# A change to a kernel

A Trainium2 kernel in raw Bass. Each change is traced through the code before it is run; then its result is given, and at the end why.

## The inputs

From the reference program:

~~~python
D_MODEL = 1024
BATCH = 1
SEQ = 256
DEPTH = 2
CHUNK = 64
PLE_DIM = 256
RMS_EPS = 1e-6
LRU_WIDTH = D_MODEL // 2
LRU_BLOCKS = 8
LRU_BLOCK = LRU_WIDTH // LRU_BLOCKS
CONV_WIDTH = 4
LRU_C = 8.0
ATT_HEADS = 8
ATT_HEAD_DIM = 64
ATT_WIDTH = ATT_HEADS * ATT_HEAD_DIM
IDX_HEADS = 8
IDX_DIM = 64
MAX_TOP_K = 256
Q_BLOCK = 128
N_BUCKETS = 32
MAX_DISTANCE = 128
EV_SPLIT = (LRU_WIDTH, LRU_WIDTH, ATT_WIDTH, ATT_WIDTH, ATT_WIDTH, IDX_HEADS * IDX_DIM, IDX_DIM, IDX_HEADS)
EV_IN = LRU_WIDTH * 2 + ATT_WIDTH * 3 + IDX_HEADS * IDX_DIM + IDX_DIM + IDX_HEADS
EV_OUT = LRU_WIDTH + ATT_WIDTH
RET_HEADS = 8
RET_QK_DIM = D_MODEL // RET_HEADS
RET_V_DIM = 2 * D_MODEL // RET_HEADS
RET_QK_WIDTH = RET_HEADS * RET_QK_DIM
RET_V_WIDTH = RET_HEADS * RET_V_DIM
OD_SPLIT = (RET_QK_WIDTH, RET_QK_WIDTH, RET_V_WIDTH, RET_V_WIDTH)
OD_IN = 2 * RET_QK_WIDTH + 2 * RET_V_WIDTH
ROPE_BASE = 10000.0
GN_EPS = 1e-5
N_GROUPS = 4
EXPERTS_PER_GROUP = 8
TOP_K_EXPERTS = 2
~~~

The reference program's inputs, by name, type and shape:

~~~text
x: float32 [1, 256, 1024]
p: float32 [2, 1, 256, 256]
rel_bias: float32 [32, 8]
mix_norm_g: float32 [2, 1024]
ffn_norm_g: float32 [2, 1024]
ple_norm_g: float32 [2, 1024]
ev_w_in: float32 [1, 1024, 3144]
ev_conv_w: float32 [1, 4, 512]
ev_conv_b: float32 [1, 512]
ev_lru_wa: float32 [1, 8, 64, 64]
ev_lru_ba: float32 [1, 512]
ev_lru_wx: float32 [1, 8, 64, 64]
ev_lru_bx: float32 [1, 512]
ev_lru_lambda: float32 [1, 512]
ev_q_norm_g: float32 [1, 64]
ev_k_norm_g: float32 [1, 64]
ev_w_out: float32 [1, 1024, 1024]
od_w_in: float32 [1, 1024, 6144]
od_gn_g: float32 [1, 2048]
od_w_out: float32 [1, 2048, 1024]
moe_w_group: float32 [2, 1024, 4]
moe_w_expert: float32 [2, 1024, 32]
moe_w_gate: float32 [2, 32, 1024, 512]
moe_w_up: float32 [2, 32, 1024, 512]
moe_w_down: float32 [2, 32, 512, 1024]
ple_w_up: float32 [2, 256, 1024]
ple_w_gate: float32 [2, 1024, 1024]
~~~

## The kernel

This version passes the check below. Parts that the changes do not touch are left out, as marked.

~~~python
from contextlib import ExitStack
import concourse.bass as bass
from concourse import mybir
ALU = mybir.AluOpType
ACT = mybir.ActivationFunctionType
F32 = mybir.dt.float32
I32 = mybir.dt.int32
AX = mybir.AxisListType.X
ds = bass.ds
P = 128
D = 1024
KD = D // P
S = 256
NT = S // P
BLK = 512
SLOT = KD * BLK
RING = 6
NSLOT = 10
DEPTH = 3
SPARE = RING
EARLY = 5
TAIL = NSLOT * SLOT + 2336
NH = 8
HD = 64
CH = 64
TOPK = 64
TOP = 2
NE = 32
NG = 4
EPG = NE // NG
FF = 512
KF = FF // P
PAIRS = 2 * S
TOK = 32
UNITS = S // TOK
QUARTERS = 4
QD = D // QUARTERS
VD = 256
EPS = 1e-6
GN_EPS = 1e-5
GELU_C = 0.7978845608028654
BANKS = 8
VECS = 82
KEPT = 4 * P + PAIRS + 2 * NE + EPG + NH + VECS
REL0 = S - 1
MASK = -1.0e30
TAKEN = -3.0e38
OUTSIDE = -1.0e38
class Loads:
    def __init__(self):
        even = [("iq", 0), ("q", 1), ("xa", 2), ("k", 3), ("ga", 4), ("v", 5), ("out0", 0), ("out1", 1)]
        odd = [("gate0_0", 7), ("gate0_1", 9), ("rq0", 0), ("rq1", 1), ("rk0", 2), ("rk1", 3), ("rv0", 4), ("rv1", 5),
               ("rv2", 0), ("rv3", 1), ("rg0", 2), ("rg1", 3), ("rg2", 4), ("rg3", 5)]
        odd += [(f"rout{c}", c) for c in range(4)]
        self.plain = [even, odd, [("gate1_0", 1), ("gate1_1", 2)]]
        self.at, self.turn, used = {}, {}, [0] * (NSLOT + 1)
        for name, slot in sum(self.plain, [("up0", NSLOT), ("up1", NSLOT)]):
            used[slot] += 1
            self.at[name], self.turn[name] = slot, used[slot]
GATE, UP, DOWN = range(3)
AHEAD = (GATE, DEPTH)
EXPERT_SLOTS = [[[2, 3, 4], [5, 9, 8], [0, 7, 1]], [[4, 5, 9], [8, 7, 0], [1, 2, 3]]]
def turns(l, j):
    return (NE - 1 - j) // DEPTH + 1 if l else 0
def own_turns(l, kind, j):
    return turns(l, j) - l * ((kind, j) == (GATE, 0))
ROTATED = ("rq0", "rq1", "rk0", "rk1")
GATE_LAG, BACK_LAG = 2, 4
HEAD_STEPS = NH + BACK_LAG
def pe_jobs():
    jobs = []
    xt = lambda w: [f"{w}_{c}" for c in range(4)]
    moe = lambda l: ([f"ffnT{l}_00", f"ffnT{l}_01", f"up{l}_00", f"up{l}_01", f"ffnT{l}_10", f"ffnT{l}_11", f"route{l}_0",
                      f"route{l}_1", f"up{l}_10", f"count{l}", f"up{l}_11"] + [f"acc{l}_{q}" for q in range(QUARTERS)])
    after = lambda l: ([f"hT{l}_{t}{c}" for t in range(2) for c in range(2)]
                       + [f"gate{l}_{t}{n}" for t in range(2) for n in range(2)])
    first_tile = ["mixT1_00", "mixT1_01"]
    jobs += xt("mixT0") + ["iq0", "iq1", "ikw", "bias"]
    jobs += ["q0", "q1"] + [f"dots{t}_{c}" for t in range(NT) for c in range(4)] + ["qn0", "qn1", "xa0", "xa1"]
    jobs += ["k0", "k1", "kn0", "kn1", "ga0", "ga1"] + [f"lru{m}" for m in range(4)]
    jobs += ["v0", "v1"] + [f"logit{t}_{c}" for t in range(NT) for c in range(4)]
    jobs += [f"out_{t}{n}" for t in range(2) for n in range(2)]
    jobs += ["probT00_0", "probT00_1", "probT10_0", "probT10_1", "probT11_0", "probT11_1", "pv0", "pv1", "gain0"]
    jobs += moe(0) + after(0) + first_tile
    jobs += ["rq0_0", "rq1_0", "mixT1_10", "mixT1_11", "rq0_1", "rq1_1"]
    for i, w in enumerate(ROTATED):
# ... lines 87 to 111 left out
    bank, turn, used = {}, {}, [0] * BANKS
# ... lines 113 to 123 left out
        bank[name], turn[name] = b, used[b]
    return bank, turn
def trunk(nc, x, ple_norm_g, ev_w_in, ev_w_out, od_w_in, od_w_out, moe_w_gate, moe_w_up, moe_w_down, ple_w_up,
          ple_w_gate, l_kept, l_bias, l_index, l_lru, l_route, l_p, c_rope, c_decay, out):
    loads = Loads()
    JOBS = pe_jobs()
    assert len(set(JOBS)) == len(JOBS)
    BANK, TURN = banks_of(JOBS)
    bias_scratch = nc.dram_tensor("bias_scratch", (NH, BLK), F32).ap()
    bias_copies = nc.dram_tensor("bias_copies", (P, NH * BLK), F32).ap()
    with ExitStack() as ctx:
        def sb(name, shape, dt=F32):
            return ctx.enter_context(nc.sbuf_tensor(name, shape, dt))
        def sem(name):
            return ctx.enter_context(nc.semaphore(name))
# ... lines 139 to 143 left out
        xT = sb("xT", [P, KD, S])
# ... lines 145 to 147 left out
        ident, before, ones, headmean = (cmain[:, i * P:(i + 1) * P] for i in range(4))
# ... lines 149 to 173 left out
        ps = ctx.enter_context(nc.psum_tensor("ps", [P, BANKS, 512], F32))
        def view(off, *dims, base=arena):
            n = 1
            for d in dims:
                n *= d
            assert base is not arena or off + n <= 18720, off + n
            v = base[:, off:off + n]
            names = "abcd"[:len(dims)]
            if len(dims) == 1:
                return v
            return v.rearrange(f"p ({' '.join(names)}) -> p {' '.join(names)}", **dict(zip(names, dims)))
        xT2 = xT[:, :, :].rearrange("p k s -> p (k s)")
        def held(i, k, cols):
            return big[:, i * SLOT:i * SLOT + k * cols].rearrange("p (k n) -> p k n", k=k)
        def slot(name, k, cols):
            return held(loads.at[name], k, cols)
        R = 0
# ... lines 191 to 230 left out
        apart = view(o, NT, TOK); o += 64
        share = view(o, NT, TOK); o += 64
        o = NSLOT * SLOT - RING * SLOT + BLK
        th = view(o, 2, P); o += 256
        hid = view(o, P // KF, KF); o += 128
        hidT = view(o, KF, TOK); o += 128
        shareT = view(o, S); o += 256
        yb = view(o, QD); o += 256
        landed = [sem(f"landed{i}") for i in range(NSLOT + 1)]
        weights_landed = [[sem(f"{w}_landed{j}") for w in ("gate", "up", "down")] for j in range(DEPTH)]
        spare_landed = sem("spare_landed")
        block_read = sem("block_read")
        bank_full = [sem(f"bank_full{i}") for i in range(BANKS)]
        bank_free = [sem(f"bank_free{i}") for i in range(BANKS)]
        h_loaded = [sem(f"h_loaded{t}") for t in range(NT)]
        const_loaded, table_loaded, pT_loaded = sem("const_loaded"), sem("table_loaded"), sem("pT_loaded")
        bias_stored, bias_copied, bias_loaded = sem("bias_stored"), sem("bias_copied"), sem("bias_loaded")
        ikw_loaded = sem("ikw_loaded")
# ... lines 249 to 270 left out
        h_ready = sem("h_ready")
# ... lines 272 to 290 left out
        def bank(name):
            return ps[:, BANK[name], :]
        def full(eng, name):
            eng.wait_ge(bank_full[BANK[name]], TURN[name])
        def emptied(name, ins):
            ins.then_inc(bank_free[BANK[name]], 1)
        def taken(eng, name):
            eng.wait_ge(bank_free[BANK[name]], TURN[name])
        def units(l, e):
            return UNITS * (NE * l + 1) + e * UNITS
        def pick_units(l, e):
            return UNITS * (NE + 1) * l + e * UNITS
        def done(l, e):
            return UNITS * NE * l + e * UNITS
        class Steps:
            def __init__(self, eng, sem):
                self.eng, self.sem, self.n = eng, sem, 0
            def __call__(self, ins):
                self.n += 1
                ins.then_inc(self.sem, 1)
            def sync(self):
                self.eng.wait_ge(self.sem, self.n)
        def bc(ap, axis, shape):
            return ap.unsqueeze(axis).to_broadcast(shape)
        even = ev_w_in[0].rearrange("(k p) n -> p k n", p=P)
        oddw = od_w_in[0].rearrange("(k p) n -> p k n", p=P)
        COL = {"xa": 0, "ga": 512, "q": 1024, "k": 1536, "v": 2048, "iq": 2560}
        eg = [moe_w_gate[l].rearrange("e (p k) n -> p e k n", p=P) for l in range(2)]
        eu = [moe_w_up[l].rearrange("e (p k) n -> p e k n", p=P) for l in range(2)]
        ed = [moe_w_down[l].rearrange("e (p k) n -> p e k n", p=P) for l in range(2)]
        RELEASE = {"iq": "iq1", "q": "q1", "xa": "xa1", "k": "k1", "ga": "ga1", "v": "v1", "out1": "out_11",
# ... lines 322 to 326 left out
        BLOCK_READ = {"out0": 1, "rout0": 2, "rout1": 3, "rout2": 4}
        block = ctx.enter_context(nc.Block())
        @block.sync
        def _(sync):
# ... lines 331 to 348 left out
            def read_by(name):
                if name in BLOCK_READ:
                    sync.wait_ge(block_read, BLOCK_READ[name])
                else:
                    full(sync, RELEASE[name])
            def expert_read(l, kind, e):
                sync.wait_ge(y_full if kind == DOWN else gu_full, units(l, e) + UNITS)
            def slot_free(i):
                if i in holder:
                    how, *what = holder[i]
                    how(*what)
            def plain(name):
                i = loads.at[name]
                slot_free(i)
                dst, src = source(name)
                sync.dma_start(dst, src).then_inc(landed[i], 16)
                holder[i] = read_by, name
            def expert(l, kind, e, j):
                w = (eg, eu, ed)[kind][l]
                dst = held(EXPERT_SLOTS[l][j][kind], *((KF, D) if kind == DOWN else (KD, BLK)))
                sync.dma_start(dst.unsqueeze(1), w[:, ds(e, 1), :, :]).then_inc(weights_landed[j][kind], 16)
            def arena_free(l):
                if l:
                    full(sync, "yT3_1")
                else:
                    taken(sync, "logit1_3")
            for t in range(NT):
                sync.dma_start(h[:, t, :], x[0, t * P:(t + 1) * P, :]).then_inc(h_loaded[t], 16)
# ... lines 377 to 391 left out
            for l in range(2):
                for name, _ in loads.plain[l][RING * (1 - l):]:
                    plain(name)
                for e in range(DEPTH):
                    for kind in range(3):
# ... lines 397 to 400 left out
                        if i < RING:
                            slot_free(i)
                        elif i == RING + 1 and l == 0:
                            full(sync, "pv1")
                        expert(l, kind, e, e)
                if l:
                    full(sync, "rout_11")
                else:
                    full(sync, "pv1")
                sync.dma_start(held(SPARE, KD, BLK), eg[l][:, AHEAD[1], :, :]).then_inc(spare_landed, 16)
                for e in range(DEPTH, DEPTH + 2):
                    for kind in range(3):
                        if (kind, e) != AHEAD:
                            expert_read(l, kind, e - DEPTH)
                            expert(l, kind, e, e % DEPTH)
                with sync.Fori(0, (NE - DEPTH - 2) // DEPTH) as it:
                    for j in range(DEPTH):
                        for kind in range(3):
                            e = it * DEPTH + 2 + j
                            expert_read(l, kind, e)
                            expert(l, kind, e + DEPTH, (2 + j) % DEPTH)
                for e in range(NE - DEPTH, NE):
                    for kind in range(3):
                        holder[EXPERT_SLOTS[l][e % DEPTH][kind]] = expert_read, l, kind, e
            for name, _ in loads.plain[2]:
                plain(name)
            for t in range(NT):
                sync.wait_ge(h_ready, 5 * NT + t + 1)
                sync.dma_start(out[0, t * P:(t + 1) * P, :], h[:, t, :]).then_inc(stored, 16)
            sync.wait_ge(stored, 16 * NT)
        @block.tensor
        def _(pe):
            next_job = [0]
            def begin(name):
                j = next_job[0]
                assert JOBS[j] == name, (JOBS[j], name)
                next_job[0] += 1
                if TURN[name] > 1:
                    pe.wait_ge(bank_free[BANK[name]], TURN[name] - 1)
                return bank(name)
            def end(name, ins):
                ins.then_inc(bank_full[BANK[name]], 1)
            def arrived(name):
                pe.wait_ge(landed[loads.at[name]], 16 * loads.turn[name])
                return name
            def transposes(name, sources, base=0):
                b = begin(name)
                for i, src in enumerate(sources):
                    ins = nc.tensor.transpose(b[:, i * P:(i + 1) * P], src, ident)
                end(name, ins)
            def features(names, w, rhs):
                for half, name in enumerate(names):
                    b = begin(name)
                    for i in range(2):
                        m = 2 * half + i
                        for k in range(KD):
                            ins = nc.tensor.matmul(b[:, i * S:(i + 1) * S], w[:, k, m * P:(m + 1) * P], rhs[:, k, :],
                                                   start=k == 0, stop=k == KD - 1)
                    end(name, ins)
            def tokens(names, w, first=0):
                for t, name in enumerate(names, first):
                    b = begin(name)
                    for k in range(KD):
                        ins = nc.tensor.matmul(b, xT[:, k, t * P:(t + 1) * P], w[:, k, :], start=k == 0,
                                               stop=k == KD - 1)
                    end(name, ins)
            def rows(name, lhs, blocks, kper, tiles=range(NT)):
                part = held_rows(name, tiles, kper)
                for i, blk in enumerate(blocks):
                    part(lhs, blk, i * kper, kper * len(blocks))
            def held_rows(name, tiles=range(NT), kper=4):
                banks = {}
                def part(lhs, blk, k0, kt):
                    w = slot(arrived(blk), kper, D)
                    for t in tiles:
                        for half in range(2):
                            job = f"{name}_{t}{half}"
                            if k0 == 0:
                                banks[job] = begin(job)
                            for kk in range(kper):
                                k = k0 + kk
                                ins = nc.tensor.matmul(banks[job], lhs(k, t), w[:, kk, half * 512:(half + 1) * 512],
                                                       start=k == 0, stop=k == kt - 1)
                            if k == kt - 1:
                                end(job, ins)
                    if blk in BLOCK_READ:
                        ins.then_inc(block_read, 1)
                return part
            def gain_rows(l):
                b = begin(f"gain{l}")
                pe.wait_ge(dgain_ready, l + 1)
                for q in range(QUARTERS):
                    ins = nc.tensor.matmul(b[TOK * q:TOK * q + TOK, 0:QD], ones[:, 0:TOK], dgain[:, 2 * q:2 * q + 2, :],
                                           start=True, stop=True)
                end(f"gain{l}", ins)
            def norm_transposes(name, count, src):
                for c in range(4):
                    if c == 0:
                        pe.wait_ge(*count)
                    transposes(f"{name}_{c}", [src[:, t, k * P:(k + 1) * P] for k in (2 * c, 2 * c + 1)
                                               for t in range(NT)])
# ... lines 502 to 532 left out
            def head_means(names, srcs):
                for i, (name, src) in enumerate(zip(names, srcs)):
                    b = begin(name)
                    taken(pe, src)
                    end(name, nc.tensor.matmul(b, headmean, sq[:, i, :], start=True, stop=True))
# ... lines 538 to 588 left out
            def moe(l):
                def embed(t, half, k):
                    name = f"up{l}_{t}{half}"
                    w = slot(f"up{l}", 2, D)
                    ins = nc.tensor.matmul(bank(name) if k else begin(name), pT[:, l, k, t * P:(t + 1) * P],
                                           w[:, k, half * 512:(half + 1) * 512], start=k == 0, stop=k == 1)
                    if k:
                        end(name, ins)
                def turn_rows(t):
                    pe.wait_ge(xn_ready, NT * (2 * l + 1) + t + 1)
                    for c in range(2):
                        transposes(f"ffnT{l}_{t}{c}", [xn_t[:, t, k * P:(k + 1) * P] for k in range(4 * c, 4 * c + 4)])
                def route(t):
                    for c in range(2):
                        taken(pe, f"ffnT{l}_{t}{c}")
                    b = begin(f"route{l}_{t}")
                    for k in range(KD):
                        ins = nc.tensor.matmul(b[:, 0:NG + NE], xT[:, k, t * P:(t + 1) * P], wroute[:, l, k, :],
                                               start=k == 0, stop=k == KD - 1)
                    end(f"route{l}_{t}", ins)
                def settled(b):
                    pe.wait_ge(bank_free[b], max(TURN[j] for j in JOBS[:next_job[0]] if BANK[j] == b))
                pe.wait_ge(route_loaded, 16)
                pe.wait_ge(pT_loaded, 16)
# ... lines 613 to 623 left out
                A = assign[:, 2].rearrange("p t g e -> p t (g e)")
# ... lines 625 to 629 left out
                end(f"count{l}", nc.tensor.matmul(b[:, 96:96 + NE], before, A[:, 1, :], start=False, stop=True))
                def gather(ready, by):
                    if ready is not None:
                        pe.wait_ge(pick_ready, ready)
                    for t in range(NT):
                        for q in range(QUARTERS):
                            ins = nc.tensor.matmul(ps[TOK * q:TOK * q + TOK, 4, 0:QD], pick[:, t, :],
                                                   xn_t[:, t, q * QD:(q + 1) * QD], start=t == 0, stop=t == NT - 1)
                    ins.then_inc(picked_full, by)
                def weights(kind, n, j, e=None):
                    if (kind, e) == AHEAD:
                        pe.wait_ge(spare_landed, 16 * (l + 1))
                        return held(SPARE, KD, BLK)
                    if (kind, j) == (GATE, 0) and e != 0:
                        n = n - 1
                    pe.wait_ge(weights_landed[j][kind], 16 * own_turns(l, kind, j) + 16 + n * 16)
                    return held(EXPERT_SLOTS[l][j][kind], *((KF, D) if kind == DOWN else (KD, BLK)))
                def gate_up(n, j, by, e=None):
                    w = [weights(kind, n, j, e).rearrange("p k (b h n) -> p k h b n", b=2, h=2) for kind in (GATE, UP)]
                    for k in range(KD):
                        for i in range(4):
                            ins = nc.tensor.matmul(ps[TOK * i:TOK * i + TOK, 5, 0:2 * P].rearrange("p (b n) -> p b n", b=2),
                                                   xe[:, k, :], w[i // 2][:, k, i % 2], start=k == 0, stop=k == KD - 1)
                    ins.then_inc(gu_full, by)
                def turn_share(by):
                    for t in range(NT):
                        for q in range(QUARTERS):
                            ins = nc.tensor.matmul(ps[TOK * q:TOK * q + TOK, 6, t * P:(t + 1) * P], share[:, t, :], ident,
                                                   start=True, stop=True)
                    ins.then_inc(share_full, by)
                def down(n, j, by):
                    wd = weights(DOWN, n, j)
                    for k in range(KF):
                        for q in range(QUARTERS):
                            ins = nc.tensor.matmul(ps[TOK * q:TOK * q + TOK, 7, 0:QD], hidT[:, k, :],
                                                   wd[:, k, q * QD:(q + 1) * QD], start=k == 0, stop=k == KF - 1)
                    ins.then_inc(y_full, by)
                def combine(by, first=False):
                    for t in range(NT):
                        for q in range(QUARTERS):
                            ins = nc.tensor.matmul(ps[:, q, t * QD:(t + 1) * QD], shareT[TOK * q:TOK * q + TOK, t * P:(t + 1) * P],
                                                   yb[TOK * q:TOK * q + TOK, :], start=first and t == 0, stop=True,
                                                   skip_group_check=True)
                    ins.then_inc(combined, by)
                def step(e, n, j, peeled=None):
                    u, p = units(l, e), pick_units(l, e)
                    pe.wait_ge(xe_ready, u + UNITS)
                    gate_up(n, j, UNITS, peeled)
                    gather(p + 2 * UNITS, UNITS)
                    pe.wait_ge(share_ready, done(l, e) + UNITS)
                    turn_share(UNITS)
                    pe.wait_ge(hidT_ready, u + UNITS)
                    down(n, j, UNITS)
                    pe.wait_ge(share_taken, u + UNITS)
                    pe.wait_ge(y_taken, u + UNITS)
                    combine(UNITS, peeled == 0)
                def chunks(e, n, j, peeled=None):
                    with pe.Fori(1, UNITS + 1) as c:
                        u = units(l, e)
                        gather(pick_units(l, e) + c, 1)
                        pe.wait_ge(xe_ready, u + c)
                        gate_up(n, j, 1, peeled)
                        pe.wait_ge(share_ready, done(l, e) + c)
                        turn_share(1)
                        pe.wait_ge(hidT_ready, u + c)
                        down(n, j, 1)
                        pe.wait_ge(share_taken, u + c)
                        pe.wait_ge(y_taken, u + c)
                        combine(1)
                def experts(one):
                    for e in range(EARLY):
                        one(e, e // DEPTH, e % DEPTH, e)
                    with pe.Fori(0, (NE - EARLY) // DEPTH) as it:
                        for j in range(DEPTH):
                            one(it * DEPTH + EARLY + j, it + (EARLY + j) // DEPTH, (EARLY + j) % DEPTH)
                def after():
                    for t in range(NT):
                        pe.wait_ge(h_ready, NT * (3 * l + 1) + t + 1)
                        for c in range(2):
                            transposes(f"hT{l}_{t}{c}", [h[:, t, k * P:(k + 1) * P] for k in range(4 * c, 4 * c + 4)])
                    for t in range(NT):
                        for c in range(2):
                            taken(pe, f"hT{l}_{t}{c}")
                        part = held_rows(f"gate{l}", (t,))
                        for i in range(2):
                            part(lambda k, t: xT[:, k, t * P:(t + 1) * P], f"gate{l}_{i}", 4 * i, 8)
                            if (l, t, i) == (0, 1, 0):
                                first_rows(0)
# ... lines 718 to 746 left out
            def first_rows(t):
                pe.wait_ge(xn_ready, NT * 2 + t + 1)
                for c in range(2):
                    transposes(f"mixT1_{t}{c}", [xn_t[:, t, k * P:(k + 1) * P] for k in range(4 * c, 4 * c + 4)])
# ... lines 751 to 758 left out
            def turn_rotated(i):
                for t in range(NT):
                    n = 2 * i + t
                    pe.wait_ge(rot_ready, n + 1)
                    transposes(f"{ROTATED[i]}T_{t}", [rotd[:, n % 2, j * P:(j + 1) * P] for j in range(4)])
# ... lines 764 to 778 left out
            def out_block(c):
                for t in range(NT):
                    taken(pe, f"yT{c}_{t}")
                routs(lambda k, t: yT[k // 4][:, k % 4, t * P:(t + 1) * P], f"rout{c}", 4 * c, 16)
# ... lines 783 to 813 left out
        def _(act):
            a = Steps(act, act_step)
            sc = nc.scalar
            def load(dst, src, s):
                act.dma_start(dst, src).then_inc(s, 16)
            load(kept[:, :], l_kept, const_loaded)
            load(view(R + 3072, NH + BLK)[0:NE, :], l_bias, table_loaded)
            def norm(i, ready, tiles=range(NT)):
                for t in tiles:
                    act.wait_ge(*ready(t))
                    sc.activation(xn[:, t * D:(t + 1) * D], h[:, t, :], ACT.Square,
                                  accum_out=nrm[:, t:t + 1]).then_inc(sumsq_ready, 1)
            def copy_out(name, dst, src, scale=1.0):
                full(act, name)
                emptied(name, sc.activation(dst, src, ACT.Copy, scale=scale))
            def gained(name, g, c):
                full(act, name)
                for i in range(2):
                    ins = sc.activation(xT[:, 2 * c + i, :], bank(name)[:, i * S:(i + 1) * S], ACT.Identity,
                                        scale=g[:, 2 * c + i:2 * c + i + 1])
                emptied(name, ins)
# ... lines 835 to 851 left out
            def raw_and_square(name, which, i):
                full(act, name)
                a(sc.activation(qkT[:, which, 2 * i:2 * i + 2, :].rearrange("p m s -> p (m s)"), bank(name), ACT.Copy))
                emptied(name, sc.activation(sq[:, i, :], bank(name), ACT.Square))
# ... lines 856 to 866 left out
            def roots(first):
                for i in range(2):
                    act.wait_ge(qms_ready, first + i + 1)
                    sc.activation(rsq[:, i, :], rsq[:, i, :], ACT.Sqrt).then_inc(qstd_ready, 1)
# ... lines 871 to 914 left out
            def mixed(t):
                name = f"mixT1_{t}1"
                full(act, name)
                for i in range(4):
                    ins = sc.activation(xT[:, 4 + i, t * P:(t + 1) * P], bank(name)[:, i * P:(i + 1) * P], ACT.Identity,
                                        scale=gmix[:, 1, 4 + i:5 + i])
                emptied(name, ins)
            def moe(l):
# ... lines 923 to 930 left out
                def embedded(t, half):
                    name = f"up{l}_{t}{half}"
                    full(act, name)
                    a(sc.activation(raw[:, t, half * 512:(half + 1) * 512], bank(name), ACT.Copy))
                    emptied(name, sc.activation(bank(name), bank(name), ACT.Square,
                                                accum_out=nrm[:, 4 + 2 * t + half:5 + 2 * t + half]))
# ... lines 937 to 942 left out
                act.wait_ge(info_ready, l + 1)
                def tanh(value, by):
                    act.wait_ge(gu_full, value)
                    sc.activation(th[0:2 * TOK].rearrange("p b n -> p (b n)"), ps[0:2 * TOK, 5, 0:2 * P], ACT.Tanh,
                                  scale=0.5).then_inc(tanh_done, by)
                def take_share(value, by):
                    act.wait_ge(share_full, value)
                    sc.activation(shareT, ps[:, 6, 0:S], ACT.Copy).then_inc(share_taken, by)
                def take_y(value, by):
                    act.wait_ge(y_full, value)
                    sc.activation(yb, ps[:, 7, 0:QD], ACT.Copy).then_inc(y_taken, by)
                count = act.value_load(most[0:1, l:l + 1], min_val=0, max_val=S)
                with act.If(count < TOK + 1):
                    with act.Fori(0, NE) as e:
                        for take in (tanh, take_share, take_y):
                            take(units(l, e) + UNITS, UNITS)
                with act.Else():
                    with act.Fori(0, NE) as e:
                        with act.Fori(1, UNITS + 1) as c:
                            for take in (tanh, take_share, take_y):
                                take(units(l, e) + c, 1)
                for t in range(NT):
                    copy_out(f"hT{l}_{t}1", xT[:, 4:8, t * P:(t + 1) * P], bank(f"hT{l}_{t}1").rearrange(
                        "p (m s) -> p m s", m=4))
                for n in range(4):
                    name = f"gate{l}_{n // 2}{n % 2}"
                    if n >= 2:
                        act.wait_ge(sig_used, 4 * l + n - 1)
                    full(act, name)
                    emptied(name, sc.activation(sig[:, n % 2, :], bank(name), ACT.Tanh, scale=0.5))
                    if n == 1 and l == 0:
                        norm(2, lambda t: (h_ready, NT * 2 + t + 1), (0,))
                        mixed(0)
            moe(0)
            norm(2, lambda t: (h_ready, NT * 2 + t + 1), (1,))
            mixed(1)
            def turned_out(j):
                i, c = divmod(j, 2)
                for t in range(NT):
                    name = f"{ROTATED[j]}T_{t}"
                    copy_out(name, rkT[:, i, 4 * c:4 * c + 4, t * P:(t + 1) * P],
                             bank(name).rearrange("p (h s) -> p h s", h=4))
# ... lines 985 to 999 left out
        def _(dve):
            v = Steps(dve, dve_step)
            ve = nc.vector
            def normalise(i, t):
                dve.wait_ge(sumsq_ready, NT * i + t + 1)
                ve.tensor_scalar(nrm[:, 2 + t:3 + t], nrm[:, t:t + 1], 1.0 / D, EPS, ALU.mult,
                                 ALU.add).then_inc(ms_ready, 1)
                dve.wait_ge(rstd_ready, NT * i + t + 1)
                ve.tensor_scalar(xn[:, t * D:(t + 1) * D], h[:, t, :], nrm[:, 2 + t:3 + t], None,
                                 ALU.mult).then_inc(xn_ready, 1)
            def gained(name, g, c):
                full(dve, name)
                for i in range(2):
                    ins = ve.tensor_scalar(xT[:, 2 * c + i, :], bank(name)[:, i * S:(i + 1) * S],
                                           g[:, 2 * c + i:2 * c + i + 1], None, ALU.mult)
                    if i == 0:
                        v(ins)
                emptied(name, ins)
            def add_rows(name, norm=None):
                for t in range(NT):
                    for half in range(2):
                        job = f"{name}_{t}{half}"
                        hh = h[:, t, half * 512:(half + 1) * 512]
                        full(dve, job)
                        emptied(job, ve.tensor_tensor(hh, hh, bank(job), ALU.add))
                        taken(dve, job)
                    dve.sem_inc(h_ready, 1)
                    if t == 0 and norm is not None:
                        normalise(norm, 0)
# ... lines 1029 to 1157 left out
            for t in range(NT):
# ... lines 1159 to 1172 left out
                v.sync()
                ve.tensor_scalar(soft[:, 0, t, :], soft[:, 0, t, :], -1.0, None, ALU.mult).then_inc(max_ready, 1)
            for t in range(NT):
                keys = (t + 1) * P
# ... lines 1177 to 1181 left out
            def gain_diagonals(l):
                ve.tensor_tensor(dgain, bc(ident, 1, [P, KD, P]), bc(gffn[:, l, :], 2, [P, KD, P]),
                                 ALU.mult).then_inc(dgain_ready, 1)
                full(dve, f"gain{l}")
                emptied(f"gain{l}", ve.transpose(gT, bank(f"gain{l}")[:, 0:QD].rearrange("p (m k) -> p k m", k=KD)))
            gain_diagonals(0)
            add_rows("out", 1)
            def mixed(t):
                name = f"mixT1_{t}0"
                full(dve, name)
                emptied(name, ve.tensor_tensor(xT[:, 0:4, t * P:(t + 1) * P], bank(name).rearrange("p (m s) -> p m s", m=4),
                                               bc(gmix[:, 1, 0:4], 2, [P, 4, P]), ALU.mult))
            def moe(l):
                def turned(t):
                    name = f"ffnT{l}_{t}0"
                    full(dve, name)
                    emptied(name, ve.tensor_tensor(xT[:, 0:4, t * P:(t + 1) * P],
                                                   bank(name).rearrange("p (m s) -> p m s", m=4),
                                                   bc(gffn[:, l, 0:4], 2, [P, 4, P]), ALU.mult))
# ... lines 1201 to 1235 left out
                v.sync()
                ve.tensor_scalar(chosen, rest, TAKEN, None, ALU.is_equal).then_inc(assign_ready, 1)
                v(ve.tensor_tensor(ex[:, :, 0:NG], grp, bc(best, 2, [P, NT, NG]), ALU.subtract))
                v(ve.tensor_tensor(ex[:, :, NG:NG + 1], top[:, :, 1:2], top[:, :, 0:1], ALU.subtract))
# ... lines 1240 to 1254 left out
                def weighed():
# ... lines 1256 to 1268 left out
                    ins.then_inc(wgt_ready, 1)
                def turn_picked(value, pick_value, turn, by):
                    dve.wait_ge(picked_full, pick_value)
                    ve.transpose(xe, ps[:, 4, 0:QD].rearrange("p (m k) -> p k m", k=KD)).then_inc(xturn_done, by)
                    dve.wait_ge(xturn_done, turn)
                    ve.tensor_tensor(xe, xe, gT, ALU.mult).then_inc(xe_ready, by)
                def hidden(value, by):
                    t2, u2 = th[0:2 * TOK].rearrange("p b n -> p (b n)"), ps[0:2 * TOK, 5, 0:2 * P]
                    dve.wait_ge(tanh_done, value)
                    ve.scalar_tensor_tensor(out=t2, in0=t2, scalar=1.0, in1=u2, op0=ALU.add,
                                            op1=ALU.mult).then_inc(gated_done, by)
                    dve.wait_ge(gated_done, value)
                    for b in range(2):
                        ins = ve.scalar_tensor_tensor(
                            out=hid[2 * TOK * b:2 * TOK * b + 2 * TOK].rearrange("p m k -> p (m k)"), in0=th[0:2 * TOK, b, :],
                            scalar=0.5, in1=ps[2 * TOK:P, 5, b * P:(b + 1) * P], op0=ALU.mult, op1=ALU.mult)
                    ins.then_inc(hid_done, by)
                    dve.wait_ge(hid_done, value)
                    ve.transpose(hidT, hid.rearrange("p m k -> p k m")).then_inc(hidT_ready, by)
                def turn_narrow(e):
                    turn_picked(units(l, e) + UNITS, pick_units(l, e) + UNITS, done(l, e) + UNITS, UNITS)
                def hidden_narrow(e):
                    hidden(units(l, e) + UNITS, UNITS)
# ... lines 1292 to 1318 left out
                with dve.Else():
# ... lines 1320 to 1325 left out
                    scaled()
                    with dve.Fori(EARLY, NE) as e:
                        with dve.Fori(1, UNITS + 1) as c:
                            turn_picked(units(l, e) + c, pick_units(l, e) + UNITS + c, done(l, e) + c, 1)
                            hidden(units(l, e) + c, 1)
                for t in range(NT):
                    hq = h[:, t, :].rearrange("p (q n) -> p q n", q=QUARTERS)
                    dve.wait_ge(combined, UNITS * NE * (l + 1))
                    ve.tensor_tensor(hq, hq, ps[:, 0:QUARTERS, t * QD:(t + 1) * QD], ALU.add).then_inc(h_ready, 1)
                dve.wait_ge(h_ready, NT * (3 * l + 2))
                for q in range(QUARTERS):
                    dve.sem_inc(bank_free[BANK[f"acc{l}_{q}"]], 1)
                for t in range(NT):
                    full(dve, f"hT{l}_{t}0")
                    emptied(f"hT{l}_{t}0", ve.tensor_copy(xT[:, 0:4, t * P:(t + 1) * P],
                                                          bank(f"hT{l}_{t}0").rearrange("p (m s) -> p m s", m=4)))
                for n in range(4):
                    t, half = divmod(n, 2)
                    cols = slice(half * 512, (half + 1) * 512)
                    taken(dve, f"gate{l}_{t}{half}")
                    ve.scalar_tensor_tensor(out=sigp[:, n % 2, :], in0=sig[:, n % 2, :], scalar=1.0,
                                            in1=ple[:, t, cols], op0=ALU.add, op1=ALU.mult).then_inc(sig_used, 1)
# ... lines 1348 to 1377 left out
            def odd_back(c, t):
                name = f"yT{c}_{t}"
                full(dve, name)
                emptied(name, ve.tensor_tensor(yT[c][:, :, t * P:(t + 1) * P],
                                               bank(name).rearrange("p (k s) -> p k s", k=4),
                                               bc(ggn[:, 4 * c:4 * c + 4], 2, [P, 4, P]), ALU.mult))
# ... lines 1384 to 1434 left out
        def _(pool):
# ... lines 1436 to 1440 left out
            def root(i):
                for t in range(NT):
                    pool.wait_ge(ms_ready, NT * i + t + 1)
                    po.tensor_tensor(nrm[:, 2 + t:3 + t], nrm[:, 2 + t:3 + t], neghalf[:, 0:1],
                                     ALU.pow).then_inc(rstd_ready, 1)
# ... lines 1446 to 1452 left out
            def moe(l):
                root(2 * l + 1)
                def pick_rows(e, columns, turn, by):
                    po.tensor_tensor(apart, bc(columns, 1, [P, NT, TOK]),
                                     rk[:, 0, :, ds(e, 1)].to_broadcast([P, NT, TOK]),
                                     ALU.subtract).then_inc(apart_ready, by)
                    pool.wait_ge(apart_ready, turn)
                    pool.sem_inc(pick_begun, 1)
                    po.tensor_scalar(pick, apart, 0.0, None, ALU.is_equal).then_inc(pick_ready, by)
                def weigh(e, turn, by):
                    pool.wait_ge(pick_ready, turn)
                    pool.sem_inc(weigh_begun, 1)
                    po.tensor_tensor(share, pick, rk[:, 1, :, ds(e, 1)].to_broadcast([P, NT, TOK]), ALU.mult).then_inc(share_ready, by)
                def rstd():
                    pool.wait_ge(gu_full, units(l, DEPTH) + UNITS)
                    pool.dma_start(pleg, ple_norm_g[l:l + 1, :].to_broadcast([P, D])).then_inc(pleg_loaded, 16)
                    pool.wait_ge(ple_ms_ready, l + 1)
                    po.tensor_tensor(nrm[:, 2:4], nrm[:, 2:4], neghalf[:, 0:2], ALU.pow).then_inc(ple_rstd_ready, 1)
# ... lines 1471 to 1477 left out
                    def picked_and_weighed(e):
                        pool.wait_ge(picked_full, pick_units(l, e))
                        pick_rows(e, iota[:, 1:1 + TOK], done(l, e) + UNITS, UNITS)
                        pool.wait_ge(share_full, units(l, e))
                        weigh(e, pick_units(l, e) + UNITS, UNITS)
# ... lines 1483 to 1489 left out
                    def picked_and_weighed(e, c):
                        pool.wait_ge(picked_full, pick_units(l, e) + UNITS + c - 1)
                        pick_rows(e, iota[:, ds(c * TOK - (TOK - 1), TOK)], done(l, e) + c, 1)
                        pool.wait_ge(share_full, units(l, e) + c - 1)
                        weigh(e, pick_units(l, e) + c, 1)
# ... lines 1495 to 1504 left out
            root(2)
            pool.wait_ge(h_ready, NT * 3)
            pool.dma_start(decay, c_decay).then_inc(odd_loaded, 16)
            pool.dma_start(rope, c_rope).then_inc(odd_loaded, 16)
# ... lines 1509 to 1519 left out
_INS = ["x", "ple_norm_g", "ev_w_in", "ev_w_out", "od_w_in", "od_w_out", "moe_w_gate", "moe_w_up", "moe_w_down",
# ... lines 1521 to 1576 left out
def kernel(**inputs):
    import concourse.bacc as _bacc
    from concourse.bass_utils import run_bass_kernel_spmd as _run
    nc = _bacc.Bacc("TRN2", target_bir_lowering=False, num_devices=1)
    arrays, args = {}, []
    for name, a in _laid_out(inputs).items():
        arrays[f"in_{name}_dram"] = a
        args.append(nc.dram_tensor(f"in_{name}_dram", a.shape, mybir.dt.from_np(a.dtype), kind="ExternalInput").ap())
    args.append(nc.dram_tensor("out_dram", (1, S, D), F32, kind="ExternalOutput").ap())
    trunk(nc, *args)
    r = _run(nc, [arrays], core_ids=[0])
    return r.results[0]["out_dram"]
~~~

## The check

Each version is built for the chip and then run in the instruction-level simulator with its race detector on. The run must end, and the outputs must be finite and agree with the reference within bounds. A version can fail by a data race, a semaphore race, a deadlock, NaN or inf, wrong values, a read of memory that it has not written, or a refusal by the build. The simulator fills memory that was never written with NaN and refuses most reads of bytes that still belong to an earlier tile.

## Change 1, to the kernel above

~~~diff
--- before.py
+++ after.py
@@ -18,7 +18,7 @@
 NSLOT = 10
 DEPTH = 3
 SPARE = RING
-EARLY = 5
+EARLY = 4
 TAIL = NSLOT * SLOT + 2336
 NH = 8
 HD = 64
@@ -26,6 +26,7 @@
 TOPK = 64
 TOP = 2
 NE = 32
+LAST = NE - 1
 NG = 4
 EPG = NE // NG
 FF = 512
@@ -60,10 +61,11 @@
 GATE, UP, DOWN = range(3)
 AHEAD = (GATE, DEPTH)
 EXPERT_SLOTS = [[[2, 3, 4], [5, 9, 8], [0, 7, 1]], [[4, 5, 9], [8, 7, 0], [1, 2, 3]]]
-def turns(l, j):
-    return (NE - 1 - j) // DEPTH + 1 if l else 0
-def own_turns(l, kind, j):
-    return turns(l, j) - l * ((kind, j) == (GATE, 0))
+def ring_turn(kind, e):
+    return e % DEPTH if kind != GATE or e < DEPTH else (e - 1) % DEPTH
+def earlier(l, kind, j):
+    apart = DEPTH if kind == GATE else LAST
+    return l * sum(ring_turn(kind, e) == j for e in range(NE) if e != apart)
 ROTATED = ("rq0", "rq1", "rk0", "rk1")
 GATE_LAG, BACK_LAG = 2, 4
 HEAD_STEPS = NH + BACK_LAG
@@ -72,8 +74,7 @@
     xt = lambda w: [f"{w}_{c}" for c in range(4)]
     moe = lambda l: ([f"ffnT{l}_00", f"ffnT{l}_01", f"up{l}_00", f"up{l}_01", f"ffnT{l}_10", f"ffnT{l}_11", f"route{l}_0",
                       f"route{l}_1", f"up{l}_10", f"count{l}", f"up{l}_11"] + [f"acc{l}_{q}" for q in range(QUARTERS)])
-    after = lambda l: ([f"hT{l}_{t}{c}" for t in range(2) for c in range(2)]
-                       + [f"gate{l}_{t}{n}" for t in range(2) for n in range(2)])
+    after = lambda l: [f"{w}{l}_{t}{i}" for t in range(2) for w in ("hT", "gate") for i in range(2)]
     first_tile = ["mixT1_00", "mixT1_01"]
     jobs += xt("mixT0") + ["iq0", "iq1", "ikw", "bias"]
     jobs += ["q0", "q1"] + [f"dots{t}_{c}" for t in range(NT) for c in range(4)] + ["qn0", "qn1", "xa0", "xa1"]
@@ -239,6 +240,7 @@
         landed = [sem(f"landed{i}") for i in range(NSLOT + 1)]
         weights_landed = [[sem(f"{w}_landed{j}") for w in ("gate", "up", "down")] for j in range(DEPTH)]
         spare_landed = sem("spare_landed")
+        half_landed = [[sem(f"{w}_half_landed{i}") for i in range(2)] for w in ("up", "down")]
         block_read = sem("block_read")
         bank_full = [sem(f"bank_full{i}") for i in range(BANKS)]
         bank_free = [sem(f"bank_free{i}") for i in range(BANKS)]
@@ -367,6 +369,12 @@
                 w = (eg, eu, ed)[kind][l]
                 dst = held(EXPERT_SLOTS[l][j][kind], *((KF, D) if kind == DOWN else (KD, BLK)))
                 sync.dma_start(dst.unsqueeze(1), w[:, ds(e, 1), :, :]).then_inc(weights_landed[j][kind], 16)
+            def last_halves(l, kind):
+                k = (KF if kind == DOWN else KD) // 2
+                dst = held(EXPERT_SLOTS[l][LAST % DEPTH][kind], *((KF, D) if kind == DOWN else (KD, BLK)))
+                for i in range(2):
+                    sync.dma_start(dst[:, i * k:(i + 1) * k, :], (eg, eu, ed)[kind][l][:, LAST, i * k:(i + 1) * k, :]).then_inc(
+                        half_landed[kind - 1][i], 16)
             def arena_free(l):
                 if l:
                     full(sync, "yT3_1")
@@ -408,20 +416,24 @@
                 else:
                     full(sync, "pv1")
                 sync.dma_start(held(SPARE, KD, BLK), eg[l][:, AHEAD[1], :, :]).then_inc(spare_landed, 16)
-                for e in range(DEPTH, DEPTH + 2):
-                    for kind in range(3):
-                        if (kind, e) != AHEAD:
-                            expert_read(l, kind, e - DEPTH)
-                            expert(l, kind, e, e % DEPTH)
-                with sync.Fori(0, (NE - DEPTH - 2) // DEPTH) as it:
+                for kind in (UP, DOWN):
+                    expert_read(l, kind, 0)
+                    expert(l, kind, DEPTH, 0)
+                expert(l, GATE, EARLY, ring_turn(GATE, EARLY))
+                with sync.Fori(0, (LAST - EARLY) // DEPTH) as it:
                     for j in range(DEPTH):
-                        for kind in range(3):
-                            e = it * DEPTH + 2 + j
-                            expert_read(l, kind, e)
-                            expert(l, kind, e + DEPTH, (2 + j) % DEPTH)
+                        e = it * DEPTH + EARLY + j
+                        for kind in (UP, DOWN):
+                            expert_read(l, kind, it * DEPTH + EARLY - DEPTH + j)
+                            expert(l, kind, e, (EARLY + j) % DEPTH)
+                        expert_read(l, GATE, it * DEPTH + EARLY - DEPTH + 1 + j)
+                        expert(l, GATE, it * DEPTH + EARLY + 1 + j, (EARLY + j) % DEPTH)
+                for kind in (UP, DOWN):
+                    expert_read(l, kind, LAST - DEPTH)
+                    last_halves(l, kind)
                 for e in range(NE - DEPTH, NE):
                     for kind in range(3):
-                        holder[EXPERT_SLOTS[l][e % DEPTH][kind]] = expert_read, l, kind, e
+                        holder[EXPERT_SLOTS[l][ring_turn(kind, e)][kind]] = expert_read, l, kind, e
             for name, _ in loads.plain[2]:
                 plain(name)
             for t in range(NT):
@@ -640,13 +652,20 @@
                     if (kind, e) == AHEAD:
                         pe.wait_ge(spare_landed, 16 * (l + 1))
                         return held(SPARE, KD, BLK)
-                    if (kind, j) == (GATE, 0) and e != 0:
-                        n = n - 1
-                    pe.wait_ge(weights_landed[j][kind], 16 * own_turns(l, kind, j) + 16 + n * 16)
+                    if kind == GATE and e is None:
+                        j = (j - 1) % DEPTH
+                    elif e is not None:
+                        n = n if kind != GATE or e < DEPTH else (e - 1) // DEPTH
+                        j = ring_turn(kind, e)
+                    if kind == GATE or e != LAST:
+                        pe.wait_ge(weights_landed[j][kind], 16 * earlier(l, kind, j) + 16 + n * 16)
                     return held(EXPERT_SLOTS[l][j][kind], *((KF, D) if kind == DOWN else (KD, BLK)))
-                def gate_up(n, j, by, e=None):
-                    w = [weights(kind, n, j, e).rearrange("p k (b h n) -> p k h b n", b=2, h=2) for kind in (GATE, UP)]
+                def gate_up(nn, j, by, e=None):
+                    w = [weights(kind, n, j, e).rearrange("p k (b h n) -> p k h b n", b=2, h=2)
+                         for kind, n in ((GATE, nn[0]), (UP, nn[1]))]
                     for k in range(KD):
+                        if e == LAST and k % (KD // 2) == 0:
+                            pe.wait_ge(half_landed[0][k // (KD // 2)], 16 * (l + 1))
                         for i in range(4):
                             ins = nc.tensor.matmul(ps[TOK * i:TOK * i + TOK, 5, 0:2 * P].rearrange("p (b n) -> p b n", b=2),
                                                    xe[:, k, :], w[i // 2][:, k, i % 2], start=k == 0, stop=k == KD - 1)
@@ -657,9 +676,11 @@
                             ins = nc.tensor.matmul(ps[TOK * q:TOK * q + TOK, 6, t * P:(t + 1) * P], share[:, t, :], ident,
                                                    start=True, stop=True)
                     ins.then_inc(share_full, by)
-                def down(n, j, by):
-                    wd = weights(DOWN, n, j)
+                def down(nn, j, by, peeled=None):
+                    wd = weights(DOWN, nn[1], j, peeled)
                     for k in range(KF):
+                        if peeled == LAST and k % (KF // 2) == 0:
+                            pe.wait_ge(half_landed[1][k // (KF // 2)], 16 * (l + 1))
                         for q in range(QUARTERS):
                             ins = nc.tensor.matmul(ps[TOK * q:TOK * q + TOK, 7, 0:QD], hidT[:, k, :],
                                                    wd[:, k, q * QD:(q + 1) * QD], start=k == 0, stop=k == KF - 1)
@@ -679,7 +700,7 @@
                     pe.wait_ge(share_ready, done(l, e) + UNITS)
                     turn_share(UNITS)
                     pe.wait_ge(hidT_ready, u + UNITS)
-                    down(n, j, UNITS)
+                    down(n, j, UNITS, peeled)
                     pe.wait_ge(share_taken, u + UNITS)
                     pe.wait_ge(y_taken, u + UNITS)
                     combine(UNITS, peeled == 0)
@@ -692,22 +713,23 @@
                         pe.wait_ge(share_ready, done(l, e) + c)
                         turn_share(1)
                         pe.wait_ge(hidT_ready, u + c)
-                        down(n, j, 1)
+                        down(n, j, 1, peeled)
                         pe.wait_ge(share_taken, u + c)
                         pe.wait_ge(y_taken, u + c)
                         combine(1)
                 def experts(one):
                     for e in range(EARLY):
-                        one(e, e // DEPTH, e % DEPTH, e)
-                    with pe.Fori(0, (NE - EARLY) // DEPTH) as it:
+                        one(e, (e // DEPTH, e // DEPTH), e % DEPTH, e)
+                    with pe.Fori(0, (LAST - EARLY) // DEPTH) as it:
                         for j in range(DEPTH):
-                            one(it * DEPTH + EARLY + j, it + (EARLY + j) // DEPTH, (EARLY + j) % DEPTH)
+                            one(it * DEPTH + EARLY + j, (it + (EARLY - 1 + j) // DEPTH, it + (EARLY + j) // DEPTH),
+                                (EARLY + j) % DEPTH)
+                    one(LAST, (LAST // DEPTH, LAST // DEPTH), LAST % DEPTH, LAST)
                 def after():
                     for t in range(NT):
                         pe.wait_ge(h_ready, NT * (3 * l + 1) + t + 1)
                         for c in range(2):
                             transposes(f"hT{l}_{t}{c}", [h[:, t, k * P:(k + 1) * P] for k in range(4 * c, 4 * c + 4)])
-                    for t in range(NT):
                         for c in range(2):
                             taken(pe, f"hT{l}_{t}{c}")
                         part = held_rows(f"gate{l}", (t,))
@@ -961,10 +983,11 @@
                         with act.Fori(1, UNITS + 1) as c:
                             for take in (tanh, take_share, take_y):
                                 take(units(l, e) + c, 1)
-                for t in range(NT):
-                    copy_out(f"hT{l}_{t}1", xT[:, 4:8, t * P:(t + 1) * P], bank(f"hT{l}_{t}1").rearrange(
-                        "p (m s) -> p m s", m=4))
                 for n in range(4):
+                    if n < NT:
+                        t = n
+                        copy_out(f"hT{l}_{t}1", xT[:, 4:8, t * P:(t + 1) * P], bank(f"hT{l}_{t}1").rearrange(
+                            "p (m s) -> p m s", m=4))
                     name = f"gate{l}_{n // 2}{n % 2}"
                     if n >= 2:
                         act.wait_ge(sig_used, 4 * l + n - 1)
@@ -1332,10 +1355,10 @@
                     hq = h[:, t, :].rearrange("p (q n) -> p q n", q=QUARTERS)
                     dve.wait_ge(combined, UNITS * NE * (l + 1))
                     ve.tensor_tensor(hq, hq, ps[:, 0:QUARTERS, t * QD:(t + 1) * QD], ALU.add).then_inc(h_ready, 1)
-                dve.wait_ge(h_ready, NT * (3 * l + 2))
-                for q in range(QUARTERS):
-                    dve.sem_inc(bank_free[BANK[f"acc{l}_{q}"]], 1)
-                for t in range(NT):
+                    if t == 1:
+                        dve.wait_ge(h_ready, NT * (3 * l + 2))
+                        for q in range(QUARTERS):
+                            dve.sem_inc(bank_free[BANK[f"acc{l}_{q}"]], 1)
                     full(dve, f"hT{l}_{t}0")
                     emptied(f"hT{l}_{t}0", ve.tensor_copy(xT[:, 0:4, t * P:(t + 1) * P],
                                                           bank(f"hT{l}_{t}0").rearrange("p (m s) -> p m s", m=4)))
~~~

### Trace

1. Hunks in diff order:
   - `EARLY` 5 to 4, and new `LAST` = 31.
   - `turns`/`own_turns` replaced by `ring_turn`/`earlier`: gate ring indices and layer-1 offsets of `weights_landed`.
   - `after` job order becomes hT, gate per tile: bank and turn assignment.
   - Four `half_landed` semaphores.
   - `last_halves`: up and down of expert 31 as two DMAs each.
   - The sync refill loop and the `holder` map.
   - PE `weights`, `gate_up`, `down`, both callers, `experts` and `after`.
   - ACT order of hT copies against gate tanh.
   - DVE order: residual add, accumulator bank release and hT copy per tile.

2. Sync refills, first trips. Experts 0..2 are loaded, then gate 3 goes to SPARE. Up and down 3 go to turn 0 after `expert_read(l, kind, 0)`. Gate 4 has `ring_turn(GATE, 4)` = 0 and no wait of its own. Does that overwrite gate 0 while it is read? The UP trip just before waited `gu_full` >= units(l,0)+8. That count is posted by the last matmul of expert 0's `gate_up`, which reads gate and up together. MATMULs complete in program order, so gate 0 is done.

3. Loop trips, `(LAST - EARLY) // DEPTH` = 27/3 = 9.
   - it=0, j=0: up/down 4 into turn 1 after expert 1; gate 5 into turn 1 after expert 2, although gate 1 was its holder. That is late but safe.
   - it=0, j=2: up/down 6 into turn 0 after expert 3; gate 7 into turn 0 after expert 4, its holder.
   - it=4, j=1: e=17 into turn 2 after 14; gate 18 into turn 2 after expert 16. `ring_turn(GATE, 15)` = 2, so the holder was gate 15, read earlier.
   
   The j=2 case needs care: gate e+1 sits in turn e%3, and its predecessor there is gate e-2. The wait names it*3+2+j = e-2. For it=4, j=1 this is 15, not 16, which corrects that line.
   - it=8, j=2: e=30 into turn 0 after 27; gate 31 into turn 0 after 28.
   
   Then up/down 31 go to turn 31%3 = 1 after expert 28, its holder. Every overwrite follows its last reader.

4. Can the sync queue and PE wait on each other? Expert 3 needs up/down 3, queued after expert 0 only. Expert 4 needs gate 4 (queued already) and up/down 4 (after expert 1). Gate e+1 waits on expert e-2, and up e+1 behind it also waits on expert e-2. Nothing queued ahead of expert e's weights waits on expert e or later. No cycle.

5. PE wait counts at l=0. Peeled 0..2 use n=0 and turn e. Expert 3: gate from SPARE; up n=1, turn 0, wait 32, the second load there (0, 3).
   - Loop it=0, j=0, e=4: passed j=1, nn=(1,1). Gate: j=(1-1)%3=0, wait 32; loads there are 0 and 4. Up: turn 1, wait 32; loads 1 and 4.
   - j=1, e=5: gate turn 1, n=4//3=1; up turn 2, n=1.
   - j=2, e=6: passed j=0; gate turn 2, n=5//3=1, loads 2 and 6. Up turn 0, n=2, wait 48, loads 0, 3 and 6.
   - it=8, j=2, e=30: gate turn 2, n=9, the tenth load (2,6,...,30 has 10). Up turn 0, n=10, the eleventh.
   - Expert 31: gate turn 0, n=30//3=10, wait 176; loads 0,4,...,31 number 11.
   
   All exact. Two loads on one semaphore are never both in flight: each reload follows the read of an expert that had awaited the previous one.

6. Layer 1 offsets. `earlier(1, GATE, j)` excludes e=3: 11, 10, 10, total 31 loads. For UP/DOWN it excludes 31: 11, 10, 10. Since sync posts expert 31's up/down on `half_landed`, the totals match. The first layer-1 gate wait on turn 0 is 16*11+16 = 192, met only by the twelfth load.

7. Halves. UP: k=4, `dst[:, 0:4, :]` from `eu[l][:, 31, 0:4, :]`, both [128,4,512]. DOWN: k=2, [128,2,1024]. `kind - 1` gives 0 and 1. PE waits at k=0 and 4 for up, at 0 and 2 for down, at 16*(l+1). Does any matmul read a half before its wait? `w` from `weights` is only a view; the reads index k after the wait. In `chunks` these monotone waits repeat over eight trips and are already met. One DMA per semaphore per layer, so 16 and 32 are unambiguous, matching what the Trainium skill states in "DMA: Bandwidth & Descriptors": only the full 16 means all data landed.

8. `holder`. For e=29,30,31: gate turns 1,2,0, up/down turns 2,0,1. At l=0 slot 9 (up turn 1) waits expert 31 for `gate0_1`; slot 0 (gate turn 2) waits expert 30 for `rq0`; slot 2 (gate turn 0) waits 31. All name the true last holder.

9. `EARLY` elsewhere. DVE's printed wide loop is `dve.Fori(EARLY, NE)`, step one, so 4..31 works. Pool's `rstd` waits `gu_full` of expert 3. With four early experts, expert 3 would still be picked before `rstd` if its placement follows `range(EARLY)`. The placing lines and `scaled` are left out, so no finding can rest there. PE narrow: expert 31 waits pick_units(l,31)+16, as the old loop's last trip did.

10. `after` on PE. Jobs now run hT_00, hT_01, gate_00, gate_01, hT_10, hT_11, gate_10, gate_11. PE calls `transposes` twice, then the i=0 part begins both gates, then the next tile. `first_rows(0)` at (0,1,0) follows both gate_1x begins, as `first_tile` after `after(0)` requires. The asserts in `begin` hold.

11. DVE reorder. Is there a cycle through the accumulator banks? DVE now blocks on `full(hT_00)` before releasing acc_0..3. That closes a cycle only if hT_00's bank is one of 0..3. `banks_of` is partly left out; acc must be 0..3 because `combine` writes `ps[:, q, ...]`. A rotation after four jobs ending on bank 3 would give hT_00 bank 4, but the printed lines do not settle it. hT_01 or gate_0x in an acc bank would merely wait, because DVE needs only hT_00 to reach t==1.

12. Suppose banks 4..7 serve tile 0. Bank 4's last consumed gather was read before `xe_ready`, 5's reads precede `hidT_ready`, 6 and 7 precede `share_taken` and `y_taken`; PE waited on all of these. DVE's t=1 add reads banks 0..3 while PE writes others. hT_10 in an acc bank waits for `sem_inc`, issued after `dve.wait_ge(h_ready, NT * (3 * l + 2))`. Thus no same-bank access by two engines.

13. Data and ACT order. hT_0x writes xT columns 0:128, and gate_0x reads them after `taken`. Tile 1 writes 128:256 meanwhile, which is disjoint. PE reads `h[:, 0, :]` while DVE adds to `h[:, 1, :]`, also disjoint. ACT goes hT_01, gate_00, hT_11, gate_01, and PE produces hT_11 without needing gate_01 drained, given distinct banks. `norm(2)` waits the DVE update of tile 0, which needs gate_00 and gate_01, both earlier on ACT. No cycle appears.

14. Weighing. The ring arithmetic, counts and halves close with exact numbers. The riskiest new access is gate 4 loaded over gate 0 without its own wait; `expert_read(l, kind, 0)` for UP just above closes it. The remaining exposure is a deadlock if unseen bank assignment puts hT_00 in an accumulator bank, or if unseen uses of `EARLY` do not fit 4. Printed lines show no failure, so the expectation is a pass.

Verdict before the run: it passes the check (chance of passing: 80 in 100).

### Result

The version passed the check. It also gave the right result on a Trainium2 chip.

## Why change 1 passed

A near version deadlocked:

~~~text
DeadlockException: Deadlock detected!
simulate(): machine quiescent with 16 timeline(s) still parked — deadlock:
  core 0 I-1606: parked on SemWait { wait: SyncWait { sync_type: semaphore, id: 141, ant_name: Some("bank_free7"), wait_mode: sem_ge_imm, wait_value: Some(9), wait_reg: None }, receive_overhead_ns: 12 }
  core 0 I-193: parked on SemWait { wait: SyncWait { sync_type: semaphore, id: 126, ant_name: Some("bank_full0"), wait_mode: sem_ge_imm, wait_value: Some(13), wait_reg: None }, receive_overhead_ns: 0 }
[cut]
~~~

From that version to this one:

~~~diff
--- before.py
+++ after.py
@@ -985,6 +985,6 @@
                                 take(units(l, e) + c, 1)
                 for n in range(4):
-                    if n % 2 == 0:
-                        t = n // 2
+                    if n < NT:
+                        t = n
                         copy_out(f"hT{l}_{t}1", xT[:, 4:8, t * P:(t + 1) * P], bank(f"hT{l}_{t}1").rearrange(
                             "p (m s) -> p m s", m=4))
~~~

The fragile place is the ACT loop. After `gate0_01`, at `n == 1 and l == 0`, ACT runs `norm(2, ...)` and `mixed(0)`, and `mixed(0)` blocks on `full(act, name)` for `mixT1_01`. PE writes that bank in `first_rows(0)`, called only at `(l, t, i) == (0, 1, 0)`. In the merged PE loop that point follows tile 1's `taken(pe, f"hT{l}_{t}{c}")`, so `hT0_11` must be emptied first, and ACT empties it.

`if n < NT: t = n` copies `hT0_11` at n = 1, before `gate0_01` and before `mixed(0)`. PE can then reach `first_rows(0)`.

The near version's `n % 2 == 0`, `t = n // 2` puts that copy at n = 2, behind `mixed(0)`. ACT waits for `mixT1_01`; PE waits for `hT0_11`. The message shows waits on `bank_free7` for 9 and `bank_full0` for 13. The first is likely PE's `taken` of `hT0_11`; the message names no job, and the bank assignment is partly left out. The only changed lines are this copy's placement.

The old ACT code copied both `hT` tiles before any gate. The rule comes from the code: each engine runs its program in order, so a wait must not precede the work that its producer needs.

The trace in hindsight. The forecast was right. Step 13 came nearest: its order "hT_01, gate_00, hT_11, gate_01" is the order that prevents the cycle. It tested only `norm(2)`, though, and left out `mixed(0)` and `first_rows(0)`, the pair that deadlocks when the copy moves. Step 14 named the gate 4 load as riskiest, which is sound but not the near failure.

False words: step 3, "gate 18 into turn 2 after expert 16"; the wait is on expert 12 + 4 - 3 + 1 + 1 = 15, which the same step then corrects. The other counts recomputed hold.

Steps 9, 11 and 12 rested on left-out lines or a supposed bank layout. The simulator pass closes those doubts for the checked input, and the separate chip run gave the right result.

To carry over. When per-tile reordering moves a consumer's copies between an engine's other waits, follow each later wait on that engine, here `mixed(0)`, back to the producer's program and check that every bank the producer must first see emptied has already been emptied.
